# A change to a kernel

A Trainium2 kernel in raw Bass. Each change is traced through the code before it is run; then its result is given, and at the end why.

## The inputs

From the reference program:

~~~python
D_MODEL = 1024
BATCH = 1
SEQ = 4096
DEPTH = 1
CHUNK = 64
HEAD_DIM = 64
A_HEADS = 8
A_LEFT_CHUNKS = 8
A_BAND = (A_LEFT_CHUNKS + 1) * CHUNK
REL_CLIP = 128
B_HEADS = 8
B_KV_HEADS = 2
WINDOW = 128
B_LEFT_CHUNKS = WINDOW // CHUNK - 1
ROPE_THETA = 500000.0
ROT_DIM = HEAD_DIM // 4
D_A = A_HEADS * HEAD_DIM
D_B = B_HEADS * HEAD_DIM
D_BKV = B_KV_HEADS * HEAD_DIM
D_MIX = D_A + D_B
IN_SPLITS = (D_A, D_A, D_A, D_A, D_B, D_BKV, D_BKV, D_B)
D_IN = sum(IN_SPLITS)
PLE_DIM = 256
DN_ALPHA = (2 * DEPTH) ** 0.25
DN_BETA = (8 * DEPTH) ** -0.25
LN_EPS = 1e-5
kernel_name = "hybrid_chunked_relbias_swa_sink_deepnorm"
_drawn_inputs = setup_inputs
def setup_inputs(seed: int = 0) -> dict:
    key = jax.random.key(seed)
    ks = jax.random.split(key, 12)
    f32 = jnp.float32
    x = jax.random.normal(ks[0], (BATCH, SEQ, D_MODEL), f32)
    p = jax.random.normal(ks[1], (DEPTH, BATCH, SEQ, PLE_DIM), f32)
    positions = jnp.broadcast_to(jnp.arange(SEQ, dtype=jnp.int32)[None, :], (BATCH, SEQ))
    col_scales = (1.0, 1.0, DN_BETA, 1.0, 1.0, 1.0, DN_BETA, 1.0)
    col_scale = jnp.concatenate([jnp.full((n,), sc, f32) for n, sc in zip(IN_SPLITS, col_scales)])
    w_in = jax.random.normal(ks[2], (DEPTH, D_MODEL, D_IN), f32) * (D_MODEL ** -0.5) * col_scale
    rel_bias = jax.random.normal(ks[3], (DEPTH, A_HEADS, 2 * REL_CLIP + 1), f32) * 0.1
    sinks = jax.random.normal(ks[4], (DEPTH, B_HEADS), f32) * 0.5
    w_out = jax.random.normal(ks[5], (DEPTH, D_MIX, D_MODEL), f32) * (D_MIX ** -0.5) * DN_BETA
    ln_g = 1.0 + 0.02 * jax.random.normal(ks[6], (DEPTH, D_MODEL), f32)
    ln_b = 0.02 * jax.random.normal(ks[7], (DEPTH, D_MODEL), f32)
    w_ple_proj = jax.random.normal(ks[8], (DEPTH, PLE_DIM, D_MODEL), f32) * (PLE_DIM ** -0.5)
    w_ple_gate = jax.random.normal(ks[9], (DEPTH, D_MODEL, D_MODEL), f32) * (D_MODEL ** -0.5)
    return {"x": x, "p": p, "positions": positions, "w_in": w_in, "rel_bias": rel_bias,
            "sinks": sinks, "w_out": w_out, "ln_g": ln_g, "ln_b": ln_b,
            "w_ple_proj": w_ple_proj, "w_ple_gate": w_ple_gate}
def setup_inputs(seed=0):
    import zlib
    import numpy as np
    out = dict(_drawn_inputs(seed))
    spreads = {}
    factors = {'rel_bias': 22.336, 'sinks': 31.967, 'w_out': 2.887, 'ln_g': 7.508, 'ln_b': 7.858}
    for name, (base, spread) in spreads.items():
        noise = np.random.default_rng([zlib.crc32(name.encode()), seed]).standard_normal(out[name].shape)
        drawn = base * np.exp(spread * noise) if base else spread * noise
        out[name] = __import__('jax').numpy.asarray(drawn.astype(out[name].dtype))
    for name, factor in factors.items():
        out[name] = (out[name] * factor).astype(out[name].dtype)
    return out
~~~

## The kernel

This version passes the check below. Parts that the changes do not touch are left out, as marked.

~~~python
import numpy as np
import concourse.bass as bass
from concourse import mybir
from contextlib import ExitStack
D_MODEL, SEQ, CHUNK, HEAD = 1024, 4096, 64, 64
A_HEADS, A_LEFT, REL_CLIP = 8, 8, 128
B_HEADS, B_KV = 8, 2
THETA, ROT = 500000.0, 16
PLE = 256
LN_EPS = 1e-5
ALPHA = 2.0 ** 0.25
SCALE = HEAD ** -0.5
MASKED = -1e30
P = 128
KT = D_MODEL // P
TB = 512
HALF = SEQ // 2
JB = HALF // TB
D_A, D_B, D_KV = A_HEADS * HEAD, B_HEADS * HEAD, B_KV * HEAD
COL_QK, COL_G, COL_BQ, COL_BK, COL_BV, COL_AV = 0, 1024, 2048, 2560, 2688, 2816
D_IN = COL_AV + D_A
PW = 256
PANELS = 14
UNITS = 104
ROW_BK, ROW_BV = 1024, 1152
ROWS = 1280
NT = SEQ // P
BAND = A_LEFT // 2 + 1
NBW = BAND * P
QUADS = SEQ // TB
PARTS = 8
PART = NT // PARTS
QSLOTS = 4
RING = 4
PT_SLOTS = 4
A_TURN = 2 * NT
A_QUADS = A_TURN // 4
A_DRAIN = 8
B_HALF = SEQ // 2
B_UNITS = B_HALF // (4 * CHUNK)
B_ALL = B_HEADS * B_UNITS
DRAIN_STRIPS = 7
DRAIN_LOADS = 4
STRIPS = 7
B_DRAIN = 9
X_CHUNKS = 4 * JB
X_RING = 3
ALPHA32 = float(np.float32(ALPHA))
def b_unit(u):
    kv, half, i = u // (4 * B_UNITS), u // (2 * B_UNITS) % 2, u // 2 % B_UNITS
    return 2 * kv + u % 2, half, i
def a_unit(turn, i, lag):
    v = i - lag
    if v >= A_TURN or (v < 0 and isinstance(turn, int) and turn == 0):
        return None
    return A_TURN * turn + v, v % A_TURN // NT, v % NT
def build(nc, xT, x, pT, pos, w_in, rel_rev, sinks, w_out, w_gate, w_ple, ln_g, ln_b, rope_const, out):
    f32, f32r, i32 = mybir.dt.float32, mybir.dt.float32r, mybir.dt.int32
    ALU, ACT, AX = mybir.AluOpType, mybir.ActivationFunctionType, mybir.AxisListType
    ctx = ExitStack()
    with ctx:
        def sem(name):
            return ctx.enter_context(nc.semaphore(name))
        def scratch(name, shape):
            return nc.dram_tensor(name, shape, f32, kind="Internal").ap()
# ... lines 66 to 75 left out
        psum = ctx.enter_context(nc.psum_tensor("psum", [P, 8, 512], f32))
        ident = ctx.enter_context(nc.sbuf_tensor("ident", [P, P], f32))
        sink_sb = ctx.enter_context(nc.sbuf_tensor("sink_sb", [P, 2, 4], f32))
        small = ctx.enter_context(nc.sbuf_tensor("small", [P, 64], f32))
        credit = ctx.enter_context(nc.sbuf_tensor("credit", [P, 8], f32))
        a_sum = ctx.enter_context(nc.sbuf_tensor("a_sum", [P, 2, NT], f32))
        a_recip = ctx.enter_context(nc.sbuf_tensor("a_recip", [P, A_HEADS * NT], f32))
        def a_low(r):
            return small[:, r:r + 1]
        stage = ExitStack()
        def sb(name, shape, dt=f32):
            return stage.enter_context(nc.sbuf_tensor(name, shape, dt))
# ... lines 88 to 128 left out
        strip = above.enter_context(nc.sbuf_tensor("strip", [P, STRIPS, D_MODEL], f32))
# ... lines 130 to 169 left out
        bexp_done, bden_step, bnormed = sem("bexp_done"), sem("bden_step"), sem("bnormed")
        bprobsT_done, bprobsT_hi, bprobsT_split = sem("bprobsT_done"), sem("bprobsT_hi"), sem("bprobsT_split")
        bv_done = sem("bv_done")
        bv_ready = sem("bv_ready")
        bvalues_done, by_low_ready, by_summed = sem("bvalues_done"), sem("by_low_ready"), sem("by_summed")
        by_gated = sem("by_gated")
        bgate_loaded = [sem(f"bgate_loaded{i}") for i in range(2)]
        by_stored = [sem(f"by_stored{i}") for i in range(2)]
        cw_loaded = [sem(f"cw_loaded{i}") for i in range(STRIPS)]
        cw_hi_done, cw_split = sem("cw_hi_done"), sem("cw_split")
        ln_loaded = sem("ln_loaded")
        y_two_loaded, y_loaded, g_loaded, p_loaded = ([sem(f"{n}_loaded{i}") for i in range(2)]
                                                      for n in ("y_two", "y", "g", "p"))
        r_loaded = sem("r_loaded")
        y_joined, g_scaled, y_ready = sem("y_joined"), sem("g_scaled"), sem("y_ready")
        xn_loaded = sem("xn_loaded")
        y_hi_done, y_split = sem("y_hi_done"), sem("y_split")
        p_hi_done, p_split = sem("p_hi_done"), sem("p_split")
        mix_done, h_done = sem("mix_done"), sem("h_done")
        hT_done, hT_hi_done, hT_split = sem("hT_done"), sem("hT_hi_done"), sem("hT_split")
        ple_done, gate_done, sig_done = sem("ple_done"), sem("gate_done"), sem("sig_done")
        ple_gated, h2_done = sem("ple_gated"), sem("h2_done")
        ln_step, normalized, scaled = sem("ln_step"), sem("normalized"), sem("scaled")
        shifted = sem("shifted")
        last_scaled, last_shifted = sem("last_scaled"), sem("last_shifted")
        inverse_done, root_done = sem("inverse_done"), sem("root_done")
        out_stored = [sem(f"out_stored{i}") for i in range(3)]
        def split_after(r, units):
            return range(2 * r, 2 * r + 2) if units == 4 and r < 2 else range(r, r + 1) if units == 8 and r < 4 else ()
        def x_after(r):
            return range(2 * (r - 1), 2 * r + (2 if r == 7 else 0)) if r > 0 else ()
        def wait_head(eng, turn, s, t):
            if isinstance(turn, int) and turn == 0 and s == 0:
                if t % PART == 0:
                    eng.wait_ge(first_loaded[t // PART], 16 * (9 if t == 0 else 7))
            elif t == 0:
                eng.wait_ge(job_loaded[s], 144 * (turn + s))
        block = ctx.enter_context(nc.Block())
        @block.sync
        def _(sp):
            for sm in (*unit_stored, *bq_stored, *by_stored, *out_stored):
                sp.sem_inc(sm, 16)
            for sm in y_stored:
                sp.sem_inc(sm, 32)
            def load_panel(col, width):
                sp.dma_start(w_raw[:, :, 0:width],
                             w_in[:, bass.ds(col, width)].rearrange("(k p) n -> p k n", p=P)).then_inc(w_loaded, 16)
            load_panel(COL_QK, PW)
            def store_unit(unit, slot, dst, n=2):
                sp.wait_ge(acc_free, unit + 9)
                src = stage_out[:, slot, 0:n, :]
                if n == 1:
                    src = stage_out[:, slot, 0, :]
                sp.dma_start(dst, src).then_inc(unit_stored[slot], 16)
            def load_x_piece(half, c):
                j, kp = c // 4, c % 4
                sp.wait_ge(x_split, half * X_CHUNKS + max(c - X_RING + 1, 0) + 2)
                sp.dma_start(x_raw[:, c % X_RING, :, :],
                             xT[2 * kp * P:2 * kp * P + 2 * P, half * HALF + j * TB:half * HALF + j * TB + TB]
                             .rearrange("(k p) t -> p k t", p=P)).then_inc(x_loaded[c % X_RING], 16)
            def load_bias(head, s, done):
                for r0, n in ((0, 192), (64, 256)):
                    sp.dma_start(bias[r0:r0 + 64, s, NBW - 256:NBW - 256 + n],
                                 bias_q_d[bass.ds(head * P + r0, 64), 0:n]).then_inc(done, 16)
            def load_job(head, s, piece, done, t0=0, t1=NT):
                cols = slice(t0 * P, t1 * P)
                if piece < 4:
                    dst, c, r0 = ((aq_hi, 0, 0), (aq_hi, 0, HEAD), (aq_lo, 1, 0), (aq_lo, 1, HEAD))[piece]
                    sp.dma_start(dst[r0:r0 + HEAD, s, cols].bitcast(f32), qk_d[c, bass.ds(head * HEAD, HEAD), cols]
                                 ).then_inc(done, 16)
                elif piece < 6:
                    c = piece - 4
                    sp.dma_start(ak[c * HEAD:c * HEAD + HEAD, s, cols].bitcast(f32),
                                 qk_d[c, bass.ds(D_A + head * HEAD, HEAD), cols]).then_inc(done, 16)
                else:
                    sp.dma_start(av[:, s, t0:t1, :].bitcast(f32),
                                 v_d[cols, bass.ds(head, 1), :, :].rearrange("(t p) h c d -> p t (h c d)", p=P)
                                 ).then_inc(done, 16)
            def first_head(part):
                for piece in range(7):
                    load_job(0, 0, piece, first_loaded[part], part * PART, (part + 1) * PART)
            for half in range(2):
# ... lines 252 to 258 left out
                def next_panel(panel, col, width):
                    sp.wait_ge(w_split, 4 * (half * PANELS + panel))
                    load_panel(col, width)
                def rows(row, j):
                    return qk_d[:, bass.ds(row, P), bass.ds(tok + j * TB, TB)].rearrange("c p t -> p c t")
                with sp.Fori(0, 2) as it:
# ... lines 265 to 276 left out
                def load_trig(n):
                    j = n % JB
                    earlier = 0 if n < 2 else 2 * (n - 1) if n <= 9 else n + 7
                    sp.wait_ge(rope_done, half * 20 + earlier + 1)
                    for r0 in (0, HEAD):
                        sp.dma_start(trig[r0:r0 + ROT, j % 2, :, :],
                                     trig_d[:, :, bass.ds(tok + j * TB, TB)].rearrange("c r t -> r c t")
                                     ).then_inc(trig_loaded[j % 2], 16)
# ... lines 285 to 292 left out
                for w in range(2):
# ... lines 294 to 297 left out
                    for j in range(JB):
                        for c in range(2):
                            sp.wait_ge(acc_free, base + 64 + 8 * w + 2 * j + c + 9)
                            for hd, stored in ((0, unit_stored), (1, bq_stored)):
                                sp.dma_start(
                                    bq_d[2 * w + c, :, bass.ds(half * JB + j, 1), :, :, hd, :]
                                    .rearrange("d b c n q -> d (b c n) q"),
                                    stage_out[hd * HEAD:hd * HEAD + HEAD, c, :, :]
                                    .rearrange("d c (n q) -> d (c n) q", q=CHUNK)).then_inc(stored[c], 16)
                        load_trig(4 * w + j + 2)
                next_panel(11, COL_BV, P)
# ... lines 309 to 344 left out
            def load_bq(group, block, which):
                pair, s, _ = b_unit(2 * B_UNITS * group)
                for c in range(2):
                    sp.dma_start(bq[c * HEAD:c * HEAD + HEAD, which, block * 2 * TB:(block + 1) * 2 * TB].bitcast(f32),
                                 bq_d[pair + which, :, s * JB + block, c, :, :, :].rearrange("d n h q -> d (n h q)")
                                 ).then_inc(bq_loaded[block], 16)
            def kv_rows(row, kv, s, c):
                lo_tok, c0, n = (0, CHUNK, B_HALF) if s == 0 else (B_HALF - CHUNK, 0, B_HALF + CHUNK)
                return slice(c0, c0 + n), qk_d[c, row + kv * HEAD:row + kv * HEAD + HEAD, lo_tok:lo_tok + n]
            def load_bk(kv, s, parts=(0, 1)):
                for dst, c in ((bk_hi, 0), (bk_lo, 1)):
                    if c not in parts:
                        continue
                    cols, src = kv_rows(ROW_BK, kv, s, c)
                    for r0 in (0, HEAD):
                        sp.dma_start(dst[r0:r0 + HEAD, s, cols].bitcast(f32), src).then_inc(bk_loaded[s], 16)
            def load_bv(kv, s):
                for c in range(2):
                    cols, src = kv_rows(ROW_BV, kv, s, c)
                    sp.dma_start(bvt[c * HEAD:c * HEAD + HEAD, s, cols], src).then_inc(bv_loaded[s], 16)
            def stage_a(it, load_next):
                for s in range(2):
# ... lines 367 to 369 left out
                    for q in range(QUADS):
# ... lines 371 to 375 left out
                        if q == 0 and more:
                            load_job(head + 1, 1 - s, 4, job_loaded[1 - s])
                            load_job(head + 1, 1 - s, 5, job_loaded[1 - s])
                        if q == 1 and more:
                            load_job(head + 1, 1 - s, 6, job_loaded[1 - s])
                        if q == QUADS - 2 and load_next:
# ... lines 382 to 384 left out
                        if q == QUADS - 1 and load_next:
                            load_job(head + 2, s, 2, job_loaded[s])
                            load_job(head + 2, s, 3, job_loaded[s])
                            load_bias(head + 2, s, job_loaded[s])
                        if not more:
                            if q < JB:
                                load_bq(0, q, 0)
# ... lines 392 to 407 left out
            load_bias(1, 1, job_loaded[1])
            with sp.Fori(0, 3) as it:
                stage_a(it, True)
            stage_a(3, False)
            for stored in y_stored:
                sp.wait_ge(stored, 32 * (A_HEADS * QUADS // QSLOTS + 1))
            sp.wait_ge(recipT_copied, 1)
            sp.dma_start(ra_d.rearrange("a h (t q) -> (a h t) q", q=P).rearrange("(b j) q -> j b q", j=P), recip_t[:, :, :]
                         ).then_inc(recip_stored, 16)
            def gated_rows(t, row, u):
                pair, s, i = b_unit(u)
                t0 = s * B_HALF + i * 4 * CHUNK
                return (t[row + pair * P:row + pair * P + P, t0:t0 + 4 * CHUNK].rearrange("(h d) t -> d h t", h=2))
            def load_bgate(u):
                sp.wait_ge(by_gated, u + 1)
                sp.dma_start(g_b[:, u % 2, :, :], gated_rows(g_d, D_A, u)).then_inc(bgate_loaded[u % 2], 16)
# ... lines 424 to 427 left out
                      + [w_ple[k * P:k * P + P, :] for k in range(2)])
            def load_strip(n):
                sp.dma_start(strip[:, n % STRIPS, :], strips[n]).then_inc(cw_loaded[n % STRIPS], 16)
            def load_tile(t, s):
                cols = bass.ds(t * P, P)
                sp.dma_start(y_two[:, s, :, :], ya_d[:, :, :, :, cols].rearrange("k c h d t -> (h d) (k c) t")
                             ).then_inc(y_two_loaded[s], 16)
                sp.dma_start(g_c[:, s, :, :], g_d[0:D_A, cols].rearrange("(k p) t -> p k t", p=P)
                             ).then_inc(g_loaded[s], 16)
                sp.wait_ge(g_scaled, t)
                for hd in range(2):
                    sp.dma_start(r_c[hd * HEAD:hd * HEAD + HEAD, :, :],
                                 ra_d[:, hd, cols].unsqueeze(0).to_broadcast([HEAD, KT // 2, P])).then_inc(r_loaded, 16)
                sp.dma_start(y_raw[:, s, KT // 2:KT, :], yb_d[:, cols].rearrange("(k p) t -> p k t", p=P)
                             ).then_inc(y_loaded[s], 16)
                if not isinstance(t, int):
                    load_p(t, s)
            def load_p(t, s):
                sp.dma_start(p_raw[:, s, :, :], pT[:, bass.ds(t * P, P)].rearrange("(k p) t -> p k t", p=P)
                             ).then_inc(p_loaded[s], 16)
            def load_x(t, slot):
                sp.dma_start(h[slot][:, :], x[bass.ds(t * P, P), :]).then_inc(xn_loaded, 16)
            def more_strips(n0, count):
                for n in range(n0, n0 + count):
                    sp.wait_ge(cw_split, n - STRIPS + 1)
                    load_strip(n)
            GROUP = 2 * B_UNITS
            strip_steps = [step for step in range(5 * B_ALL // 8, B_ALL) if step % 4 in (1, 2)][:STRIPS]
            for step in range(B_ALL + B_DRAIN - 1):
                group, since = step // GROUP, step % GROUP
                if step % 4 == 3 and group + 1 < 4:
                    sp.wait_ge(bscores_done, step + 1)
                    load_bq(group + 1, since // 4, 0)
                if step % 4 == 0 and 0 < step < 3 * GROUP + 1:
                    load_bq((step - 1) // GROUP + 1, (step - 1) % GROUP // 4, 1)
                if group in (1, 2) and since in (1, 2):
                    load_bk(1, group - 1, (since - 1,))
# ... lines 465 to 472 left out
                if u == B_ALL - 3:
                    sp.wait_ge(bvalues_done, B_ALL)
                    for stored in by_stored:
                        sp.wait_ge(stored, 16 * (3 * GROUP // 2 + 1))
                    load_tile(0, 0)
                if u == B_ALL - 2:
                    more_strips(STRIPS + DRAIN_LOADS, 2)
# ... lines 480 to 486 left out
                if STRIPS <= n < STRIPS + DRAIN_LOADS:
                    more_strips(n, 1)
            def store_out(t, slot, done=None):
                sp.wait_ge(done or shifted, 1 if done else t + 1)
                sp.dma_start(out[bass.ds(t * P, P), :], h[slot][:, :]).then_inc(out_stored[slot], 16)
            load_x(0, 0)
            more_strips(STRIPS + DRAIN_LOADS + 2, 1)
            load_tile(1, 1)
            more_strips(STRIPS + DRAIN_LOADS + 3, len(strips) - STRIPS - DRAIN_LOADS - 3)
            sp.wait_ge(by_stored[0], 16 * 33)
            sp.wait_ge(by_stored[1], 16 * 33)
            sp.sem_inc(b_over, 1)
            for t in range(2):
                load_p(t, t)
            sp.wait_ge(cw_split, len(strips))
            for dst, src in ((lng, ln_g), (lnb, ln_b)):
                sp.dma_start(dst[:, :], bass.AP(tensor=src.tensor, offset=0, ap=[[0, P], [1, D_MODEL]])
                             ).then_inc(ln_loaded, 16)
            def stage_c(t, i, stored, more=True):
                slot = (i + 1) % 3
                if stored is not None:
                    sp.wait_ge(out_stored[slot], stored + 16)
                load_x(t + 1, slot)
                if more:
                    sp.wait_ge(p_split, t + 1)
                    load_tile(t + 2, i % 2)
                store_out(t, i % 3)
            with sp.Fori(0, 5) as it:
                for i in range(6):
                    stage_c(6 * it + i, i, 16 * (2 * it + (i + 1) // 3))
            stage_c(30, 0, 16 * 10, False)
            store_out(31, 1, last_shifted)
            for slot, count in ((0, 11), (1, 11), (2, 10)):
                sp.wait_ge(out_stored[slot], 16 * count + 16)
        @block.gpsimd
        def _(pool):
            pool.memset(ident[:, :], 0.0).then_inc(setup_step, 1)
            pool.wait_ge(setup_step, 1)
            pool.affine_select(out=ident[:, :], in_=ident[:, :], compare_op=ALU.not_equal, fill=1.0, base=0,
                               pattern=[[-1, P]], channel_multiplier=1).then_inc(ident_ready, 1)
            pool.dma_start(rope_c[:, :], rope_const).then_inc(consts_loaded, 16)
            for g in range(SEQ // TB):
                pool.dma_start(work[ROT * g:ROT * g + ROT, 0, :].bitcast(i32),
                               bass.AP(tensor=pos.tensor, offset=TB * g, ap=[[0, ROT], [1, TB]])
                               ).then_inc(consts_loaded, 16)
            for hd in range(2):
                pool.dma_start(sink_sb[64 * hd:64 * hd + 64, 0, :],
                               bass.AP(tensor=sinks.tensor, offset=4 * hd, ap=[[0, 64], [1, 4]]),
                               ).then_inc(consts_loaded, 16)
            pool.wait_ge(setup, 3)
# ... lines 537 to 541 left out
            pool.memset(credit[:, 1:2], 0.0).then_inc(by_gated, 2)
            with pool.Fori(0, 32) as it:
                for s in range(2):
                    pool.wait_ge(by_summed, 2 * it + s + 4)
                    pool.wait_ge(bgate_loaded[s], 16 * it + 16)
                    yb = y_b[:, s, :, :, :].rearrange("p h c q -> p (h c q)")
                    pool.tensor_tensor(yb, yb, g_b[:, s, :, :].rearrange("p h t -> p (h t)"),
                                       ALU.mult).then_inc(by_gated, 1)
            def y_tile(t, s, first=False):
                two = y_two[:, s, :, :].rearrange("p (k c) t -> p k c t", c=2)
                pool.wait_ge(y_two_loaded[s], 8 * (t - s) + 16)
                if not first:
                    pool.wait_ge(y_split, t - 1)
                pool.tensor_tensor(y_raw[:, s, 0:KT // 2, :], two[:, :, 0, :], two[:, :, 1, :], ALU.add).then_inc(y_joined, 1)
                pool.wait_ge(g_loaded[s], 8 * (t - s) + 16)
                pool.wait_ge(r_loaded, 32 * t + 32)
                pool.tensor_tensor(g_c[:, s, :, :], g_c[:, s, :, :], r_c[:, :, :], ALU.mult).then_inc(g_scaled, 1)
                pool.wait_ge(y_joined, t + 1)
                pool.wait_ge(g_scaled, t + 1)
                pool.tensor_tensor(y_raw[:, s, 0:KT // 2, :], y_raw[:, s, 0:KT // 2, :], g_c[:, s, :, :], ALU.mult
                                   ).then_inc(y_ready, 1)
            def scale_shift(t, slot):
                pool.wait_ge(normalized, t + 1)
                pool.tensor_tensor(h[slot][:, :], h[slot][:, :], lng[:, :], ALU.mult).then_inc(scaled, 1)
                pool.wait_ge(scaled, t + 1)
                pool.tensor_tensor(h[slot][:, :], h[slot][:, :], lnb[:, :], ALU.add).then_inc(shifted, 1)
            y_tile(0, 0, True)
            y_tile(1, 1, True)
            pool.wait_ge(ln_loaded, 32)
            with pool.Fori(0, 5) as it:
                for i in range(6):
                    y_tile(6 * it + i + 2, i % 2)
# ... lines 574 to 576 left out
        def _(act):
            act.sem_inc(sig_done, 1)
            def split_w(panel, i, slot, width=PW):
                if i == 0:
                    act.wait_ge(w_loaded, 16 * (panel + 1))
                act.activation(w_hi[:, slot, 2 * i:2 * i + 2, 0:width], w_raw[:, 2 * i:2 * i + 2, 0:width],
                               ACT.Copy).then_inc(w_hi_done, 1)
            def split_x(half, c):
                slot = c % X_RING
                in_half = len(range(slot, X_CHUNKS, X_RING))
                act.wait_ge(x_loaded[slot], 16 * (half * in_half + c // X_RING + 1))
                act.activation(x_hi[:, 2 * (c % 4):2 * (c % 4) + 2, (c // 4) * TB:(c // 4) * TB + TB],
                               x_raw[:, slot, :, :], ACT.Copy).then_inc(x_hi_done, 1)
            for i in range(4):
                split_w(0, i, 0)
            for half in range(2):
# ... lines 593 to 600 left out
                def before(unit, slot):
                    act.wait_ge(acc_done, unit + 1)
                    act.wait_ge(unit_stored[slot], 8 * unit - 8 * slot + 16)
                def split_unit(unit, r):
                    before(unit, r % 2)
                    act.activation(stage_out[:, r % 2, 0, :].bitcast(f32r), psum[:, r % 8, :],
                                   ACT.Copy).then_inc(unit_act, 1)
                def panel(w, slot, units, next_width, unit_fn, last=False):
                    for r in range(units):
                        unit_fn(r)
                        for i in split_after(r, units):
                            if not last or half == 0:
                                split_w(pbase + w + 1, i, 1 - slot, next_width)
                        if last and half == 0:
                            for c in x_after(r):
                                split_x(1, c)
                with act.Fori(0, 2) as it:
                    for s in range(2):
                        def fn(r):
                            split_unit(base + 16 * it + 8 * s + r, r)
# ... lines 621 to 623 left out
                        def fn(r):
                            unit = base + 32 + 16 * it + 8 * s + r
                            act.wait_ge(acc_done, unit + 1)
                            act.wait_ge(acc_free, unit + 7)
                            act.activation(work[:, r % 2, :], psum[:, r % 8, :], ACT.Sigmoid).then_inc(unit_act, 1)
                        panel(4 + 2 * it + s, s, 8, PW, fn)
                def rope_unit(unit, n, bank, slot):
                    rope = half * 20 + n
                    act.wait_ge(acc_done, unit + 1)
                    act.wait_ge(acc_free, unit + 7)
                    act.activation(work[:, slot, :], psum[:, bank, :], ACT.Copy).then_inc(rope_row, 1)
                    act.wait_ge(rope_done, rope + 2)
                    act.wait_ge(unit_stored[slot], 8 * unit - 8 * slot + 16)
                    act.wait_ge(bq_stored[slot], half * 128 + 8 * (min(n, 16 + slot) - slot) + 16)
                    act.activation(stage_out[:, slot, 0, :].bitcast(f32r), work[:, slot, :],
                                   ACT.Copy).then_inc(unit_act, 1)
# ... lines 640 to 643 left out
                def bv(r):
                    before(base + 84 + r, r % 2)
                    act.activation(stage_out[:, r % 2, 0, :].bitcast(f32r), psum[:, 4 + r, :],
                                   ACT.Copy).then_inc(unit_act, 1)
                panel(11, 1, 4, PW, bv)
                for w in range(2):
                    def av_unit(r):
                        before(base + 88 + 8 * w + r, r % 2)
                        dst = stage_out[:, r % 2, :, :].bitcast(f32r).rearrange("p t (h c d) -> p (t h) c d", c=2, d=HEAD)
                        act.activation(dst[:, :, 0, :], psum[:, r % 8, :].rearrange("p (h d) -> p h d", d=HEAD),
                                       ACT.Copy).then_inc(unit_act, 1)
# ... lines 655 to 719 left out
            def strip_hi(n):
                dst, k = strips[n]
                act.wait_ge(cw_loaded[n % STRIPS], 16 * (n // STRIPS + 1))
                if n == KT:
                    act.wait_ge(bv_done, B_ALL // 2)
                act.activation(dst[:, k, :], strip[:, n % STRIPS, :], ACT.Copy).then_inc(cw_hi_done, 1)
            for step in range(B_ALL + B_DRAIN):
                b_step(step)
                if B_ALL <= step < B_ALL + DRAIN_STRIPS:
                    strip_hi(step - B_ALL)
            def y_tile_hi(t, s, first=False):
                act.wait_ge(y_loaded[s], 8 * (t - s) + 16)
                act.wait_ge(y_ready, t + 1)
                if not first:
                    act.wait_ge(mix_done, t)
                act.activation(y_hi[:, :, :], y_raw[:, s, :, :], ACT.Copy).then_inc(y_hi_done, 1)
            def p_tile_hi(t, s, first=False):
                act.wait_ge(p_loaded[s], 8 * (t - s) + 16)
                if not first:
                    act.wait_ge(ple_done, t - 1)
                act.activation(p_hi[:, s, :, :], p_raw[:, s, :, :], ACT.Copy).then_inc(p_hi_done, 1)
            def hT_tile_hi(t):
                act.wait_ge(hT_done, t + 1)
                act.activation(hT_hi[:, :, :].rearrange("p k t -> p (k t)"),
                               psum[:, 2:4, :].rearrange("p a b -> p (a b)"), ACT.Copy).then_inc(hT_hi_done, 1)
            def sigmoid(t):
                act.wait_ge(gate_done, t + 1)
                act.wait_ge(h2_done, t + 1)
                act.activation(sg[:, :], psum[:, 4:6, :].rearrange("p a b -> p (a b)"), ACT.Sigmoid).then_inc(sig_done, 1)
            def root(t):
                act.wait_ge(inverse_done, t + 1)
                act.activation(small[:, 15:16], small[:, 14:15], ACT.Sqrt).then_inc(root_done, 1)
# ... lines 752 to 776 left out
        def _(dve):
# ... lines 778 to 786 left out
            def split_w(panel, i, slot, width=PW):
                dve.wait_ge(w_hi_done, 4 * panel + i + 1)
                dve.tensor_tensor(w_lo[:, slot, 2 * i:2 * i + 2, 0:width], w_raw[:, 2 * i:2 * i + 2, 0:width],
                                  w_hi[:, slot, 2 * i:2 * i + 2, 0:width].bitcast(f32), ALU.subtract).then_inc(w_split, 1)
            step = [0]
            def chain(ins):
                step[0] += 1
                ins.then_inc(ln_step, 1)
                dve.wait_ge(ln_step, step[0])
            def tables():
# ... lines 797 to 808 left out
                ROUND = 12582912.0
# ... lines 810 to 815 left out
                PI = 3.1415925
# ... lines 817 to 819 left out
                chain(dve.tensor_scalar(swap[:, 0, :], swap[:, 0, :], -2.0, 1.0, ALU.mult, ALU.add))
                dve.tensor_scalar(swap[:, 1, :], swap[:, 1, :], rope_c[:, 1:2], None, ALU.mult).then_inc(setup, 1)
            for i in range(4):
                split_w(0, i, 0)
            def split_x(half, c):
                dve.wait_ge(x_hi_done, half * 16 + c + 1)
                at = (slice(None), slice(2 * (c % 4), 2 * (c % 4) + 2), slice((c // 4) * TB, (c // 4) * TB + TB))
                dve.tensor_tensor(x_lo[at], x_raw[:, c % X_RING, :, :], x_hi[at].bitcast(f32), ALU.subtract
                                  ).then_inc(x_split, 1)
            for half in range(2):
# ... lines 830 to 835 left out
                def split_unit(unit, bank, slot):
                    dve.wait_ge(unit_act, unit + 1)
                    dve.tensor_tensor(stage_out[:, slot, 1, :].bitcast(f32r), psum[:, bank, :],
                                      stage_out[:, slot, 0, :], ALU.subtract).then_inc(acc_free, 1)
                def panel(w, slot, units, next_width, unit_fn, last=False):
                    for r in range(units):
                        unit_fn(r)
                        for i in split_after(r, units):
                            if not last or half == 0:
                                split_w(pbase + w + 1, i, 1 - slot, next_width)
                        if last and half == 0:
                            for c in x_after(r):
                                split_x(1, c)
                with dve.Fori(0, 2) as it:
                    for s in range(2):
                        def fn(r):
                            split_unit(base + 16 * it + 8 * s + r, r, r % 2)
# ... lines 853 to 856 left out
                        def fn(r):
                            unit = base + 32 + 16 * it + 8 * s + r
                            dve.wait_ge(unit_act, unit + 1)
                            dve.wait_ge(unit_stored[r % 2], 8 * unit - 8 * (r % 2) + 16)
                            dve.tensor_tensor(stage_out[:, r % 2, 0, :], psum[:, r % 8, :], work[:, r % 2, :],
                                              ALU.mult).then_inc(acc_free, 1)
# ... lines 863 to 891 left out
                    def av_unit(r):
                        dve.wait_ge(unit_act, base + 88 + 8 * w + r + 1)
                        dst = stage_out[:, r % 2, :, :].rearrange("p t (h c d) -> p (t h) c d", c=2, d=HEAD)
                        dve.tensor_tensor(dst[:, :, 1, :].bitcast(f32r),
                                          psum[:, r % 8, :].rearrange("p (h d) -> p h d", d=HEAD),
                                          dst[:, :, 0, :], ALU.subtract).then_inc(acc_free, 1)
                    panel(12 + w, w, 8, PW, av_unit, w == 1)
            CHAINED = step[0]
# ... lines 900 to 990 left out
            def strip_lo(n):
                hi, lo, k = strips[n]
                dve.wait_ge(cw_hi_done, n + 1)
                dve.tensor_tensor(lo[:, k, :], strip[:, n % STRIPS, :], hi[:, k, :].bitcast(f32),
                                  ALU.subtract).then_inc(cw_split, 1)
            for step in range(B_ALL + B_DRAIN):
                b_step(step)
                if B_ALL <= step < B_ALL + DRAIN_STRIPS:
                    strip_lo(step - B_ALL)
            LN0 = CHAINED + 6
            LN_STEPS = 8
            def y_tile_lo(t, s):
                dve.wait_ge(y_hi_done, t + 1)
                dve.tensor_tensor(y_lo[:, :, :], y_raw[:, s, :, :], y_hi[:, :, :].bitcast(f32), ALU.subtract
                                  ).then_inc(y_split, 1)
            def p_tile_lo(t, s):
                dve.wait_ge(p_hi_done, t + 1)
                dve.tensor_tensor(p_lo[:, s, :, :], p_raw[:, s, :, :], p_hi[:, s, :, :].bitcast(f32),
                                  ALU.subtract).then_inc(p_split, 1)
            def residual(t, slot):
                dve.wait_ge(xn_loaded, 16 * t + 16)
                dve.wait_ge(mix_done, t + 1)
                dve.scalar_tensor_tensor(h[slot][:, :], h[slot][:, :], ALPHA32,
                                         psum[:, 0:2, :].rearrange("p a b -> p (a b)"), ALU.mult, ALU.add
                                         ).then_inc(h_done, 1)
            def hT_tile_lo(t):
                dve.wait_ge(hT_hi_done, t + 1)
                dve.tensor_tensor(hT_lo[:, :, :].rearrange("p k t -> p (k t)"),
                                  psum[:, 2:4, :].rearrange("p a b -> p (a b)"),
                                  hT_hi[:, :, :].rearrange("p k t -> p (k t)").bitcast(f32),
                                  ALU.subtract).then_inc(hT_split, 1)
            def layer_norm(t, slot):
                hs = h[slot][:, :]
                dve.wait_ge(ple_done, t + 1)
                dve.wait_ge(sig_done, t + 2)
                dve.tensor_tensor(sg[:, :], sg[:, :], psum[:, 6:8, :].rearrange("p a b -> p (a b)"),
                                  ALU.mult).then_inc(ple_gated, 1)
                dve.wait_ge(ple_gated, t + 2)
                dve.tensor_tensor(hs, hs, sg[:, :], ALU.add).then_inc(h2_done, 1)
                dve.wait_ge(h2_done, t + 2)
                dve.bn_stats(small[:, 0:6], hs[:, 0:512]).then_inc(ln_step, 1)
                dve.bn_stats(small[:, 6:12], hs[:, 512:1024]).then_inc(ln_step, 1)
                dve.wait_ge(ln_step, LN0 + LN_STEPS * t + 2)
                dve.memset(credit[:, 7:8], 0.0)
                dve.bn_aggr(small[:, 12:14], small[:, 0:12]).then_inc(ln_step, 1)
                dve.wait_ge(ln_step, LN0 + LN_STEPS * t + 3)
                var, inv, root, tmp = (small[:, c:c + 1] for c in (13, 14, 15, 16))
                dve.tensor_scalar(var, var, LN_EPS, None, ALU.add).then_inc(ln_step, 1)
                dve.wait_ge(ln_step, LN0 + LN_STEPS * t + 4)
                dve.reciprocal(inv, var).then_inc(inverse_done, 1)
                dve.wait_ge(root_done, t + 1)
                dve.tensor_tensor(tmp, root, root, ALU.mult).then_inc(ln_step, 1)
                dve.wait_ge(ln_step, LN0 + LN_STEPS * t + 5)
                dve.tensor_tensor(tmp, tmp, var, ALU.mult).then_inc(ln_step, 1)
                dve.wait_ge(ln_step, LN0 + LN_STEPS * t + 6)
                dve.tensor_scalar(tmp, tmp, -0.5, 1.5, ALU.mult, ALU.add).then_inc(ln_step, 1)
                dve.wait_ge(ln_step, LN0 + LN_STEPS * t + 7)
                dve.tensor_tensor(tmp, tmp, root, ALU.mult).then_inc(ln_step, 1)
                dve.wait_ge(ln_step, LN0 + LN_STEPS * t + 8)
                dve.tensor_scalar(hs, hs, small[:, 12:13], tmp, ALU.subtract, ALU.mult).then_inc(normalized, 1)
            dve.wait_ge(by_summed, B_ALL + 3)
            y_tile_lo(0, 0)
            for n in range(DRAIN_STRIPS, 14):
                strip_lo(n)
            dve.wait_ge(cw_split, 14)
            residual(0, 0)
            y_tile_lo(1, 1)
            for n in range(14, len(strips)):
                strip_lo(n)
            p_tile_lo(0, 0)
            p_tile_lo(1, 1)
            dve.wait_ge(cw_split, len(strips))
            hT_tile_lo(0)
            def c_step(t, i, s):
                y_tile_lo(t + 2, s)
                p_tile_lo(t + 2, s)
                residual(t + 1, (i + 1) % 3)
                hT_tile_lo(t + 1)
                layer_norm(t, i % 3)
            with dve.Fori(0, 5) as it:
                for i in range(6):
                    c_step(6 * it + i, i, i % 2)
            residual(31, 1)
            hT_tile_lo(31)
            layer_norm(30, 0)
            layer_norm(31, 1)
            dve.wait_ge(ln_loaded, 32)
            dve.wait_ge(normalized, NT)
            dve.tensor_tensor(h[1][:, :], h[1][:, :], lng[:, :], ALU.mult).then_inc(last_scaled, 1)
            dve.wait_ge(last_scaled, 1)
            dve.tensor_tensor(h[1][:, :], h[1][:, :], lnb[:, :], ALU.add).then_inc(last_shifted, 1)
        @block.tensor
        def _(pe):
            def mm(dst, lhs, rhs, start, stop):
                return pe.matmul(dst, lhs, rhs, start=start, stop=stop)
            for half in range(2):
                base = half * UNITS
                pbase = half * PANELS
                def unit(number, bank, slot, c, j):
                    pe.wait_ge(acc_free, number + 1)
                    for k in range(KT):
                        wh, wl = (w[:, slot, k, c * P:c * P + P] for w in (w_hi, w_lo))
                        xh, xl = (t[:, k, j * TB:j * TB + TB] for t in (x_hi, x_lo))
                        mm(psum[:, bank, :], wh, xh, k == 0, False)
                        mm(psum[:, bank, :], wh, xl, False, False)
                        last = mm(psum[:, bank, :], wl, xh, False, k == KT - 1)
                    last.then_inc(acc_done, 1)
                with pe.Fori(0, 5) as it:
                    for s in range(2):
                        pe.wait_ge(w_split, 4 * (pbase + 2 * it + s + 1))
# ... lines 1101 to 1108 left out
                for w in range(2):
                    pe.wait_ge(w_split, 4 * (pbase + 13 + w))
                    for r in range(8):
                        pe.wait_ge(acc_free, base + 88 + 8 * w + r + 1)
                        for tt in range(2):
                            tok = (2 * r + tt) * P
                            dst = psum[:, r, tt * PW:tt * PW + PW]
                            for k in range(KT):
                                xh, xl = (t[:, k, tok:tok + P] for t in (x_hi, x_lo))
                                wh, wl = (t[:, w, k, :] for t in (w_hi, w_lo))
                                mm(dst, xh, wh, k == 0, False)
                                mm(dst, xh, wl, False, False)
                                last = mm(dst, xl, wh, False, k == KT - 1)
                        last.then_inc(acc_done, 1)
            pe.wait_ge(ident_ready, 1)
            def a_scores(u, s, t):
                n = min(BAND, t + 1)
                w = n * P // 2
                k0 = (t + 1 - n) * P
                pe.wait_ge(scores_used, u + 1)
                for q in (aq_hi, aq_lo):
                    for a in range(2):
                        last = mm(psum[:, a, 0:w], q[:, s, t * P:t * P + P], ak[:, s, k0 + a * w:k0 + a * w + w],
                                  q is aq_hi, q is aq_lo)
                last.then_inc(scores_done, 1)
            def a_transpose(u, t):
                n = min(BAND, t + 1)
                e = t % 2
                pe.wait_ge(exp_done, u + 1)
                pe.wait_ge(probsT_split, u + 1)
                for j in range(n):
                    b = 2 + 2 * e + j // 4
                    last = pe.transpose(psum[:, b, (j % 4) * P:(j % 4) * P + P],
                                        prob[:, t % RING, NBW - (n - j) * P:NBW - (n - j - 1) * P], ident[:, :])
                last.then_inc(probsT_done, 1)
# ... lines 1144 to 1218 left out
            def b_transpose(u):
                pe.wait_ge(bnormed, u + 1)
                if u >= 2:
                    pe.wait_ge(bprobsT_split, u - 1)
                for c in range(4):
                    last = pe.transpose(psum[:, 2 + u % 2, c * P:c * P + P], prob_b[:, u % 4, c, :], ident[:, :])
                last.then_inc(bprobsT_done, 1)
            def b_values(u):
                pe.wait_ge(bprobsT_split, u + 1)
                v = u // 2
                pe.wait_ge(bv_ready, v + 1)
                pe.wait_ge(by_summed, u + 1)
                for c in range(4):
                    for pt in (ptb_hi, ptb_lo):
                        last = mm(psum[:, 4 + u % 3, c * P:c * P + P], v_b[:, v % 4, c, :], pt[:, u % 4, c, :],
                                  pt is ptb_hi, pt is ptb_lo)
                last.then_inc(bvalues_done, 1)
            pe.wait_ge(bden_step, 3)
            pe.wait_ge(recipT_copied, 1)
            for step in range(-1, B_ALL + B_DRAIN):
                for fn, lag in ((b_values, 6), (b_transpose, 3), (b_v, 3), (b_scores, -1)):
                    if 0 <= step - lag < B_ALL:
                        fn(step - lag)
            def product(bank, l_hi, l_lo, r_hi, r_lo, kts, split0=None):
                for n in range(2):
                    cols = slice(n * 512, n * 512 + 512)
                    dst = psum[:, bank + n, :]
                    for k in range(kts):
                        if split0 is not None and n == 0:
                            pe.wait_ge(cw_split, split0 + k + 1)
                        mm(dst, l_hi[:, k, :], r_hi[:, k, cols], k == 0, False)
                        mm(dst, l_hi[:, k, :], r_lo[:, k, cols], False, False)
                        last = mm(dst, l_lo[:, k, :], r_hi[:, k, cols], False, k == kts - 1)
                return last
            def mix(t, split0=None):
                pe.wait_ge(y_split, t + 1)
                if split0 is None:
                    pe.wait_ge(h_done, t)
                product(0, y_hi, y_lo, wo_hi, wo_lo, KT, split0).then_inc(mix_done, 1)
            def ple(t, s):
                pe.wait_ge(p_split, t + 1)
                pe.wait_ge(ple_gated, t + 1)
                product(6, p_hi[:, s, :, :], p_lo[:, s, :, :], wp_hi, wp_lo, 2).then_inc(ple_done, 1)
            def gate(t):
                pe.wait_ge(hT_split, t + 1)
                pe.wait_ge(sig_done, t + 1)
                product(4, hT_hi, hT_lo, wg_hi, wg_lo, KT).then_inc(gate_done, 1)
            def transpose_h(t, slot):
                pe.wait_ge(h_done, t + 1)
                for k in range(KT):
                    last = pe.transpose(psum[:, 2 + k // 4, (k % 4) * P:(k % 4) * P + P], h[slot][:, k * P:k * P + P],
                                        ident[:, :])
                last.then_inc(hT_done, 1)
# ... lines 1272 to 1287 left out
def _rope_const():
    half = ROT // 2
    inv = np.float32(THETA) ** (-np.arange(half, dtype=np.float32) / np.float32(half))
    c = np.zeros((P, 2), np.float32)
    r = np.arange(P) % ROT
    c[:, 0] = inv[r % half]
    c[:, 1] = np.where(r < half, -1.0, 1.0)
    return c
def kernel(x, p, positions, w_in, rel_bias, sinks, w_out, ln_g, ln_b, w_ple_proj, w_ple_gate):
# ... lines 1297 to 1318 left out
    aps = {n: nc.dram_tensor("in_" + n, list(a.shape), mybir.dt.from_np(a.dtype), kind="ExternalInput").ap()
           for n, a in arrays.items()}
    out = nc.dram_tensor("out", [SEQ, D_MODEL], mybir.dt.float32, kind="ExternalOutput").ap()
# ... lines 1322 to 1325 left out
~~~

## The check

Each version is built for the chip and then run in the instruction-level simulator with its race detector on. The run must end, and the outputs must be finite and agree with the reference within bounds. A version can fail by a data race, a semaphore race, a deadlock, NaN or inf, wrong values, a read of memory that it has not written, or a refusal by the build. The simulator fills memory that was never written with NaN and refuses most reads of bytes that still belong to an earlier tile.

## Change 1, to the kernel above

~~~diff
--- before.py
+++ after.py
@@ -440,8 +440,6 @@
                                  ra_d[:, hd, cols].unsqueeze(0).to_broadcast([HEAD, KT // 2, P])).then_inc(r_loaded, 16)
                 sp.dma_start(y_raw[:, s, KT // 2:KT, :], yb_d[:, cols].rearrange("(k p) t -> p k t", p=P)
                              ).then_inc(y_loaded[s], 16)
-                if not isinstance(t, int):
-                    load_p(t, s)
             def load_p(t, s):
                 sp.dma_start(p_raw[:, s, :, :], pT[:, bass.ds(t * P, P)].rearrange("(k p) t -> p k t", p=P)
                              ).then_inc(p_loaded[s], 16)
@@ -502,19 +500,32 @@
             for dst, src in ((lng, ln_g), (lnb, ln_b)):
                 sp.dma_start(dst[:, :], bass.AP(tensor=src.tensor, offset=0, ap=[[0, P], [1, D_MODEL]])
                              ).then_inc(ln_loaded, 16)
-            def stage_c(t, i, stored, more=True):
-                slot = (i + 1) % 3
-                if stored is not None:
-                    sp.wait_ge(out_stored[slot], stored + 16)
-                load_x(t + 1, slot)
-                if more:
-                    sp.wait_ge(p_split, t + 1)
-                    load_tile(t + 2, i % 2)
+            def next_tile(t, s):
+                sp.wait_ge(y_joined, t - 1)
+                sp.wait_ge(y_ready, t - 1)
+                sp.wait_ge(y_split, t - 1)
+                sp.wait_ge(p_split, t - 1)
+                load_tile(t, s)
+                load_p(t, s)
+            def stage_c(t, i, stored, tiles=True, rows=True):
+                slot = (i + 2) % 3
+                if tiles:
+                    next_tile(t + 3, (i + 1) % 2)
+                if rows:
+                    if stored is not None:
+                        sp.wait_ge(out_stored[slot], stored + 16)
+                    load_x(t + 2, slot)
                 store_out(t, i % 3)
-            with sp.Fori(0, 5) as it:
+            load_x(1, 1)
+            next_tile(2, 0)
+            stage_c(0, 0, None)
+            for i in range(1, 6):
+                stage_c(i, i, 16 * ((i + 2) // 3 - 1))
+            with sp.Fori(1, 4) as it:
                 for i in range(6):
-                    stage_c(6 * it + i, i, 16 * (2 * it + (i + 1) // 3))
-            stage_c(30, 0, 16 * 10, False)
+                    stage_c(6 * it + i, i, 16 * (2 * it + (i + 2) // 3 - 1))
+            for t in range(24, 31):
+                stage_c(t, t % 6, 16 * ((t + 2) // 3 - 1), t + 3 < 32, t + 2 < 32)
             store_out(31, 1, last_shifted)
             for slot, count in ((0, 11), (1, 11), (2, 10)):
                 sp.wait_ge(out_stored[slot], 16 * count + 16)
~~~

### Trace

1. The diff in order.
 - Hunk 1: `load_tile` no longer issues `load_p(t, s)` for a loop-valued t. This touches `p_raw` and `p_loaded`.
 - Hunk 2a: `next_tile(t, s)` is new. It waits on `y_joined`, `y_ready`, `y_split` and `p_split`, each at t-1, then loads `y_two`, `g_c`, `r_c`, `y_raw` and `p_raw`.
 - Hunk 2b: `stage_c(t, ...)` now prefetches tile t+3 (was t+2) and x row block t+2 (was t+1) into `h[(i + 2) % 3]`, waiting `out_stored[slot]` at `stored + 16`.
 - Hunk 2c: the prologue is `load_x(1, 1)`, `next_tile(2, 0)`, `stage_c(0, 0, None)` and t = 1..5. Then comes `Fori(1, 4)` for t = 6..23 and unrolled t = 24..30.

2. Coverage. Tiles: 0 and 1 are loaded as before, 2 in the prologue, and 3..31 by t = 0..28 (`t + 3 < 32`). x: 0 and 1, then 2..31 by t = 0..29. p: 0 and 1 by `for t in range(2): load_p(t, t)`, 2..31 by `next_tile`. The tile slot `(i + 1) % 2` has the parity of t+3. Stores are 0..30 plus 31. Slot counts of 11, 11 and 10 match the tail, so nothing is missing or doubled.

3. Are the slots of tile t free in `next_tile(t, s)`? The last user is tile t-2.
 - `y_two` is read by pool's add, covered by `y_joined` >= t-1.
 - `g_c` is read by the multiply that increments `y_ready`, covered at t-1.
 - `y_raw` is last read by `y_tile_lo(t-2)`, covered by `y_split` >= t-1. ACT's read precedes it through `y_hi_done`.
 - `p_raw` is covered by `p_split` >= t-1.
 - `r_c` is one buffer, covered by `sp.wait_ge(g_scaled, t)`.
 For t = 2 the values are 1, 1, 1, 1 and 2. For t = 31 they are 30 and 31. These tile buffers are guarded.

4. Can the deeper prefetch deadlock? `stage_c(0)` needs `y_split` 2 and `p_split` 2, both produced before the DVE loop. It also needs `g_scaled` 3, from pool `y_tile(2)`, whose loads were issued by `next_tile(2, 0)` and whose wait is `y_split` 1. For a middle t = 10, `next_tile(13, 1)` needs `y_split` 12, made in `c_step(9)` before its residual, and `g_scaled` 13, from pool `y_tile(12)`, loaded in stage 9. `scale_shift` calls in the pool loop are left out in part, but one for tile 9 would need x 10, issued in stage 8. No cycle shows.

5. Per-parity tile semaphores: `y_two_loaded[s]`, `g_loaded[s]` and `y_loaded[s]` carry tiles t-2 and t. The older wait was already met when t is issued, because `y_joined` and `y_ready` at t-1 follow pool's waits and `y_split` follows ACT's wait on `y_loaded`. `p_loaded[s]` is covered likewise by `p_split`. `r_loaded` is single, yet `g_scaled` >= t follows pool's wait for tile t-1. These stay unambiguous.

6. `xn_loaded` is also single: `load_x` ends in `.then_inc(xn_loaded, 16)`, and DVE's `residual(t)` does `dve.wait_ge(xn_loaded, 16 * t + 16)`. Did the old order keep one x load in flight? x(t+1) was issued in stage t, after `store_out(t-1)` had waited `shifted` >= t. That follows `normalized` t from `layer_norm(t-1)` in `c_step(t-1)`, behind `residual(t)`. So x(t) had been consumed before x(t+1) was issued.

7. Does the new order keep that?
 - x(1) is issued after `cw_split` at its full count. `strip_lo(14)` onward comes after `residual(0)` on DVE, so x(0) was waited for: closed.
 - x(2) is issued in `stage_c(0, 0, None)`. Between x(1) and x(2), SP waits only `y_joined`, `y_ready`, `y_split`, `p_split` at 1, `g_scaled` 2, then the four at 2, and `g_scaled` 3.
 - `y_split` 2 and `p_split` 2 are from `y_tile_lo(1)` and `p_tile_lo(1)`, before the DVE loop. `g_scaled` 3 is pool `y_tile(2)`, which reads tile data and never waits for x.
 - The only wait for x(1) is in `residual(1)`, inside `c_step(0)`. None of the conditions implies it.
 So x(1) and x(2) may both be in flight on `xn_loaded`.

8. Does issue order on SP rescue this? No. The Trainium skill, in "DMA: Bandwidth & Descriptors", says completion is not FIFO per issuing engine. It adds that when two DMAs in flight share one semaphore, a wait can be filled by the later one's early engine increments. Here `residual(1)` waits for 32. The count after x(0) is 16, and the next 16 can be a mixture of x(1) and x(2) increments. That is a wait different increments can meet, and `h[1]` may be read before x(1) has landed.

9. Middle trip, t = 10: x(12) is issued after `store_out(9)` waited `shifted` 10, which implies only `residual(10)`. `residual(11)` waits 192 and is in `c_step(10)`. The `y_split` 12 wait is met by `c_step(9)`. x(11) and x(12) overlap again. At t = 29, x(30) and x(31) do the same. The fault recurs on each stage.

10. Next the `h` slot guard. In stage t, slot `(t + 2) % 3` last held tile t-1. That slot's stores through tile t-1 number (t+2)//3. With the initial `sp.sem_inc(sm, 16)`, completion is 16*((t+2)//3) + 16. The call passes `16 * ((t + 2) // 3 - 1)` and `stage_c` adds 16, giving 16*((t+2)//3), one store short.

11. Check against the removed form: x(t+1) reused the slot of tile t-2, with (t+1)//3 stores, and the wait was 16*((t+1)//3) + 16, exact. The tail `16 * count + 16` agrees that the initial 16 counts. Under the new form:
 - t = 1: the wait is `out_stored[0]` >= 16, met by the initial increment. x(3) is then written into `h[0]` while `store_out(0)` may still be reading it.
 - t = 4: the wait is 32, needing store 0 only, while store 3 from `h[0]` may be in flight. Its increments go to the same semaphore.
 - t = 29: the wait is 160 for slot 1; after store 28 it should be 176.
 No other wait consults `out_stored` in between, and the `next_tile` waits say nothing of the store's completion.

12. This is a second fault: a DMA write into `h[slot]` unordered with a DMA read of it, and later an ambiguous count on `out_stored`. `stage_c(0, 0, None)` itself is safe for x(2), since `h[2]` had no earlier store.

13. Weighing. The tile guards hold, coverage is complete and no hang shows. Two faults lie on every schedule: the shared `xn_loaded` with x(1) and x(2) both outstanding, met in stage 0 at `residual(1)`, and the short `out_stored` wait, first met in stage 1. The earlier one is a semaphore race, and the later one is a data race on `h[0]` joined by a semaphore race on `out_stored`. The forecast is that the semaphore race on `xn_loaded` is reported first, with the data race the nearest alternative.

Verdict before the run: it fails with a semaphore race (chance of passing: 4 in 100).

### Result

The version failed with a semaphore race.

~~~text
SemaphoreRace: DVE (I-8665) waits for semaphore $204 xn_loaded >= 48, which can be met by SP (I-2008) (incremented it to 48) and also by SP (I-2023) (incremented it to 64): on hardware the wait may pass after either.
~~~

## Trying a fix

Steps 6 to 9 found it. The wait `xn_loaded >= 48` is `residual(2)`; SP's increment to 48 is x(2), and the one to 64 is x(3), issued in stage 1. One semaphore per parity allows both loads in flight. Steps 10 to 12's short `out_stored` wait is mended too.

~~~diff
--- before.py
+++ after.py
@@ -183,5 +183,5 @@
         r_loaded = sem("r_loaded")
         y_joined, g_scaled, y_ready = sem("y_joined"), sem("g_scaled"), sem("y_ready")
-        xn_loaded = sem("xn_loaded")
+        xn_loaded = [sem(f"xn_loaded{i}") for i in range(2)]
         y_hi_done, y_split = sem("y_hi_done"), sem("y_split")
         p_hi_done, p_split = sem("p_hi_done"), sem("p_split")
@@ -444,6 +444,6 @@
                 sp.dma_start(p_raw[:, s, :, :], pT[:, bass.ds(t * P, P)].rearrange("(k p) t -> p k t", p=P)
                              ).then_inc(p_loaded[s], 16)
-            def load_x(t, slot):
-                sp.dma_start(h[slot][:, :], x[bass.ds(t * P, P), :]).then_inc(xn_loaded, 16)
+            def load_x(t, slot, s):
+                sp.dma_start(h[slot][:, :], x[bass.ds(t * P, P), :]).then_inc(xn_loaded[s], 16)
             def more_strips(n0, count):
                 for n in range(n0, n0 + count):
@@ -488,5 +488,5 @@
                 sp.wait_ge(done or shifted, 1 if done else t + 1)
                 sp.dma_start(out[bass.ds(t * P, P), :], h[slot][:, :]).then_inc(out_stored[slot], 16)
-            load_x(0, 0)
+            load_x(0, 0, 0)
             more_strips(STRIPS + DRAIN_LOADS + 2, 1)
             load_tile(1, 1)
@@ -514,8 +514,8 @@
                 if rows:
                     if stored is not None:
-                        sp.wait_ge(out_stored[slot], stored + 16)
-                    load_x(t + 2, slot)
+                        sp.wait_ge(out_stored[slot], stored + 32)
+                    load_x(t + 2, slot, i % 2)
                 store_out(t, i % 3)
-            load_x(1, 1)
+            load_x(1, 1, 1)
             next_tile(2, 0)
             stage_c(0, 0, None)
@@ -1019,6 +1019,6 @@
                 dve.tensor_tensor(p_lo[:, s, :, :], p_raw[:, s, :, :], p_hi[:, s, :, :].bitcast(f32),
                                   ALU.subtract).then_inc(p_split, 1)
-            def residual(t, slot):
-                dve.wait_ge(xn_loaded, 16 * t + 16)
+            def residual(t, slot, s):
+                dve.wait_ge(xn_loaded[s], 8 * (t - s) + 16)
                 dve.wait_ge(mix_done, t + 1)
                 dve.scalar_tensor_tensor(h[slot][:, :], h[slot][:, :], ALPHA32,
@@ -1065,5 +1065,5 @@
                 strip_lo(n)
             dve.wait_ge(cw_split, 14)
-            residual(0, 0)
+            residual(0, 0, 0)
             y_tile_lo(1, 1)
             for n in range(14, len(strips)):
@@ -1076,5 +1076,5 @@
                 y_tile_lo(t + 2, s)
                 p_tile_lo(t + 2, s)
-                residual(t + 1, (i + 1) % 3)
+                residual(t + 1, (i + 1) % 3, (i + 1) % 2)
                 hT_tile_lo(t + 1)
                 layer_norm(t, i % 3)
@@ -1082,5 +1082,5 @@
                 for i in range(6):
                     c_step(6 * it + i, i, i % 2)
-            residual(31, 1)
+            residual(31, 1, 1)
             hT_tile_lo(31)
             layer_norm(30, 0)
~~~

x(t+2) is issued after `shifted` >= t, which follows `residual(t)`, so each parity semaphore has one load outstanding; x(2) follows `residual(0)` through `cw_split`. `stored + 32` asks for 32 at t = 1 and 176 at t = 29, always a store already issued, so no deadlock. One more semaphore is needed, likely available. A left-out use of `xn_loaded` or an overlay under `h[2]` remains the risk; a pass is likely. Chance of passing: 85 in 100.

The patched version passed the check.

The pass confirms the patched version. Parity semaphores cure the fault. `stored + 32` adds more order than was shown to be needed: x(t+2) now waits for store t-1, whose overlap is given up. No run tested that hunk alone, so the pass does not show that it was needed. The patched version was not run on a chip.

## Why change 1 failed

For a wait for at least a count, an uncounted increment is safe if it is ordered after the wait or after the increments that the wait counted. The increments of x(3) are neither. SP issues x(3) after `shifted` >= 1, which follows `residual(1)` but not the wait in `residual(2)`, and nothing makes it wait for x(2) to land. The Trainium skill's page on DMA gives the result: a later DMA's engine increments can fill an earlier count. A chip could read part of `h[2]` before x(2) lands. Before the change, `store_out(t - 1)` put `residual(t)` ahead of x(t+1).

The start differs from step 7. x(1) was issued before tile 2's loads on the same queue. The wait `g_scaled` >= 3 in `stage_c(0, 0, None)` follows the full `g_loaded` count of tile 2. Each engine's increment there lands after its earlier writes, those of x(1) among them. So x(1) has landed before x(2) is issued.

In stage 1 the wait `g_scaled` >= 4 follows tile 3, whose loads were issued before x(2). It says nothing of x(2), so the overlap opens there.

The trace in hindsight. The forecast of a semaphore race on `xn_loaded` was right, and steps 6, 8 (for its rule) and 9 decided it. Step 7 is false in "None of the conditions implies it": `g_scaled` >= 3 orders x(1) before x(2), though not through `residual(1)`. Step 7's conclusion that x(1) and x(2) may both be in flight, step 8's mixture at the 32 wait with its early read of `h[1]`, and step 13's "met in stage 0 at `residual(1)`" fall with it. Step 9's "on each stage" holds from stage 1 on. The run reported `residual(2)`.

Steps 10 and 11 count the store wait correctly: 16 against 32 at t = 1. Step 12's "unordered" was not shown. Both 128-row DMAs use SP's queue, and within one ring a later write comes after an earlier read. Nothing is ordered across engines, so this rests on both DMAs giving the same rows to the same engines. Nor is the "ambiguous count" borne out: store 3 is issued after x(3) has landed, and x(3) follows store 0 on each engine's ring. So step 13's "Two faults lie on every schedule" does not stand. Step 4 rested partly on left-out pool lines.

To carry over. When a prefetch is made one load deeper, check for each shared DMA semaphore with a wait that counts the previous load but not the next that the previous load is known to have landed before the next load is issued, for example by the consumer's wait or by the full count of a later DMA on the same queue and the same engines that was waited for; otherwise one cure is to give the loads in flight separate semaphores.
